# A change to a kernel

A Trainium2 kernel in raw Bass. Each change is traced through the code before it is run; then its result is given, and at the end why.

## The inputs

From the reference program:

~~~python
D_MODEL = 1024
BATCH = 1
SEQ = 1024
DEPTH = 2
PLE_DIM = 256
N_EVEN = (DEPTH + 1) // 2
N_ODD = DEPTH // 2
RMS_EPS = 1e-6
Q_BLOCK = 128
FOX_HEADS = 8
FOX_HEAD_DIM = 64
MLA_HEADS = 8
MLA_Q_LORA = 384
MLA_KV_LORA = 256
MLA_NOPE = 64
MLA_ROPE = 32
MLA_V = 64
ROPE_THETA = 10000.0
EVEN_SPLITS = (FOX_HEADS * FOX_HEAD_DIM, FOX_HEADS * FOX_HEAD_DIM, FOX_HEADS * FOX_HEAD_DIM,
               FOX_HEADS, MLA_Q_LORA, MLA_KV_LORA, MLA_ROPE)
EVEN_IN = sum(EVEN_SPLITS)
EVEN_MIX = FOX_HEADS * FOX_HEAD_DIM + MLA_HEADS * MLA_V
S5_CH = 512
S5_GROUP_CH = 16
S5_GROUPS = S5_CH // S5_GROUP_CH
S5_STATE = 64
GDN_HEADS = 4
GDN_HEAD_DIM = 128
GDN_W = GDN_HEADS * GDN_HEAD_DIM
GDN_CONV = 4
GDN_CHUNK = 64
ODD_SPLITS = (S5_CH, 3 * GDN_W, GDN_HEADS, GDN_HEADS, GDN_W)
ODD_IN = sum(ODD_SPLITS)
ODD_MIX = S5_CH + GDN_W
MOE_GROUPS = 4
MOE_PER_GROUP = 8
N_EXPERTS = MOE_GROUPS * MOE_PER_GROUP
MOE_TOP_K = 2
MOE_FF = 512
MOE_BLOCK = 128
~~~

The reference program's inputs, by name, type and shape:

~~~text
x: float32 [1, 1024, 1024]
p: float32 [2, 1, 1024, 256]
positions: int32 [1, 1024]
norm_mix: float32 [2, 1024]
norm_ffn: float32 [2, 1024]
ev_w_in: float32 [1, 1024, 2216]
fox_b_f: float32 [1, 8]
fox_q_norm: float32 [1, 64]
fox_k_norm: float32 [1, 64]
mla_q_a_norm: float32 [1, 384]
mla_w_q_up: float32 [1, 384, 768]
mla_kv_a_norm: float32 [1, 256]
mla_w_kv_up: float32 [1, 256, 1024]
mla_q_norm: float32 [1, 96]
mla_k_norm: float32 [1, 96]
ev_w_out: float32 [1, 1024, 1024]
od_w_in: float32 [1, 1024, 2568]
s5_a_re: float32 [1, 32, 64]
s5_a_im: float32 [1, 32, 64]
s5_b_re: float32 [1, 32, 64, 16]
s5_b_im: float32 [1, 32, 64, 16]
s5_c_re: float32 [1, 32, 16, 64]
s5_c_im: float32 [1, 32, 16, 64]
s5_d: float32 [1, 512]
s5_log_step: float32 [1, 32]
s5_w_glu: float32 [1, 512, 512]
s5_b_glu: float32 [1, 512]
gdn_conv_w: float32 [1, 4, 1536]
gdn_a_log: float32 [1, 4]
gdn_dt_bias: float32 [1, 4]
gdn_o_norm: float32 [1, 128]
od_w_out: float32 [1, 1024, 1024]
moe_w_group: float32 [2, 1024, 4]
moe_b_group: float32 [2, 4]
moe_w_expert: float32 [2, 1024, 32]
moe_b_expert: float32 [2, 32]
moe_w_gate: float32 [2, 32, 1024, 512]
moe_w_up: float32 [2, 32, 1024, 512]
moe_w_down: float32 [2, 32, 512, 1024]
ple_w_proj: float32 [2, 256, 1024]
ple_norm: float32 [2, 1024]
ple_w_gate: float32 [2, 1024, 1024]
ple_b_gate: float32 [2, 1024]
~~~

## The kernel

This version passes the check below. Parts that the changes do not touch are left out, as marked.

~~~python
from contextlib import ExitStack, contextmanager
import itertools
import math
import concourse.bass as bass
from concourse import mybir
F32 = mybir.dt.float32
BF16 = mybir.dt.bfloat16
I32 = mybir.dt.int32
U32 = mybir.dt.uint32
ALU = mybir.AluOpType
ACT = mybir.ActivationFunctionType
AX = mybir.AxisListType
P = 128
D = 1024
S = 1024
NT = S // P
KD = D // P
EPS = 1e-6
SLAB = 512
FOX_HEADS, FOX_HD = 8, 64
# ... lines 21 to 27 left out
NUMBER = itertools.count()
# ... lines 29 to 99 left out
def sbuf(nc, ctx, name, shape, dt=F32):
    return ctx.enter_context(nc.sbuf_tensor(f"{name}_{next(NUMBER)}", shape, dt))
def psum(nc, ctx, name, shape, dt=F32):
    return ctx.enter_context(nc.psum_tensor(f"{name}_{next(NUMBER)}", shape, dt))
def keep_busy(pe, c, bank, count):
    for _ in range(count):
        pe.matmul(bank[:, 0:P], c.ident[:], c.ident[:], start=True, stop=True)
def row(ap1d):
    return ap1d.rearrange("(a n) -> a n", a=1)
# ... lines 109 to 128 left out
def slab_of(w, first, width=SLAB):
    return w.rearrange("(k p) n -> p k n", p=P)[:, :, first:first + width]
# ... lines 131 to 133 left out
    half = MLA_ROPE // 2
# ... lines 135 to 146 left out
        self.rows, self.scale, self.q, self.k, self.v, self.out = rows, scale, q, k, v, out
def attention(nc, c, both, heads, pt, dv, xt, s5_t, loads):
# ... lines 149 to 158 left out
    with ExitStack() as ctx:
# ... lines 160 to 171 left out
        with stage(nc, "qk_turned", "qk_act", "qk_dve", "scored", "maxed", "exped", "low0_turned", "low1_turned",
# ... lines 173 to 306 left out
            def _(act):
# ... lines 308 to 313 left out
                def exp(n, u):
# ... lines 315 to 322 left out
                    act.activation(probs[:, u, n % 2, 0:(i + 1) * P], bank(n, u), ACT.Exp, bias=nmax[:, n % 2, u:u + 1],
                                   accum_out=total[:, (n // NT) % 2, i, u:u + 1]).then_inc(exped, 1)
# ... lines 325 to 429 left out
    step(dve.scalar_tensor_tensor(out=s, in0=s, scalar=2.0, in1=z, op0=ALU.mult, op1=ALU.mult))
# ... lines 431 to 437 left out
        step(dve.scalar_tensor_tensor(out=angle, in0=turns, scalar=-part, in1=angle, op0=ALU.mult, op1=ALU.add))
# ... lines 439 to 444 left out
    half = MLA_ROPE // 2
# ... lines 446 to 459 left out
    with nc.allow_non_contiguous_dma(reason="weights' column slabs and short rows"):
        for tile, view in loads:
# ... lines 462 to 464 left out
def even_projections(nc, c, t, j, layer, h, xt, room, fq, fk, fv, queries, keys, values, selected, joint):
# ... lines 466 to 476 left out
    normed = flat(keys)[:, 0:2 * D].rearrange("p (a n) -> p a n", a=2)
    gain_x, junk = flat(keys)[:, 2 * D:3 * D], flat(keys)[:, 3 * D:4 * D]
    half = MLA_ROPE // 2
    angle, turns, quarter = [flat(values)[:, D + a * NT * half:D + (a + 1) * NT * half].rearrange("p (t n) -> p t n", t=NT) for a in range(3)]
# ... lines 481 to 487 left out
    scale = FOX_HD ** -0.5
    with scope(joint) as ctx:
# ... lines 490 to 497 left out
        bias = sbuf(nc, ctx, "bias", [P, FOX_HEADS])
        pos_i = sbuf(nc, ctx, "pos_i", [P, NT], I32)
        pos, inv = sbuf(nc, ctx, "pos", [P, NT]), sbuf(nc, ctx, "inv", [P, half])
        ms, rms, rstd = [sbuf(nc, ctx, n, [P, NT]) for n in ("ms", "rms", "rstd")]
# ... lines 502 to 509 left out
        acc = psum(nc, ctx, "acc", [P, 4, SLAB])
# ... lines 511 to 727 left out
                step = Steps(dve, e["vec_steps"])
# ... lines 729 to 826 left out
def even_mixer(nc, c, t, h, layer, r, xt, s5_t, after):
    j = layer // 2
    wide = NT * MLA_HEADS * (MLA_HD + MLA_V), NT * FOX_HEADS * FOX_ROWS, NT * MLA_HEADS * MLA_HD, NT * FOX_HEADS * FOX_ROWS, NT * FOX_HEADS * FOX_HD
    with ExitStack() as ctx:
# ... lines 831 to 838 left out
        def pair(heads, p):
            two = heads.rearrange("p t h d -> p t (h d)")
# ... lines 841 to 850 left out
        slabs = [x.rearrange("p (k n) -> p k n", k=KD) for x in (flat_fv, place[:, 0:KD * SLAB])]
        attention(nc, c, (fox, mla), FOX_HEADS, probs_t, MLA_V, xt, s5_t, [(slabs[0], slab_of(t["ev_w_out"][j], 0))])
        m = place[:, 0:NT * D].rearrange("p (t d) -> p t d", t=NT)
        mt = place[:, NT * D:(NT + 2) * D].rearrange("p (a k n) -> p a k n", a=2, k=KD)
        mixed_t = [pair(heads, p) for heads in (fq, queries) for p in range(KD // 2)]
        ch = Choice(nc, ctx)
        spare = sbuf(nc, ctx, "spare", [P, D // 2])[:]
        normed, gains = m[:, 4:7], m[:, 7]
# ... lines 859 to 866 stand in the diff
def constants(nc, ctx):
    c = Constants()
    c.ident, c.ones, c.upto, c.before, c.causal = [
        sbuf(nc, ctx, n, [P, P]) for n in ("ident", "ones", "upto", "before", "causal")]
    c.ident16, c.causal16 = [sbuf(nc, ctx, n, [P, P], BF16) for n in ("ident16", "causal16")]
    c.slots_in = nc.dram_tensor("slots_in", (EXPERTS * REGION + P, D), F32).ap()
# ... lines 873 to 878 stand in the diff
    c.y_out = [ctx.enter_context(nc.semaphore(f"y_out{n}")) for n in range(2)]
    c.h_kept = nc.dram_tensor("h_kept", (S, D), F32).ap()
    return c
GROUPS, PER_GROUP, FF = 4, 8, 512
EXPERTS = GROUPS * PER_GROUP
REGION = S + P // 2
# ... lines 885 to 891 stand in the diff
        self.q, self.row, self.rows, self.slot = q, row, rows, slot
def expert_units():
    heavies, lights = list(range(FIXED, HEAVY)), list(range(HEAVY, EXPERTS))
    ranks, units = list(range(FIXED)), [[Part(q, 0, P)] for q in range(FIXED)]
    trios, pairs = len(heavies) // 2, (len(lights) - len(heavies) // 2) // 2
    assert 2 * trios == len(heavies) and trios + 2 * pairs == len(lights)
    def pair():
        q = len(ranks)
        ranks.extend([lights.pop(0), lights.pop(0)])
        units.append([Part(q, 0, 2 * QUAD), Part(q + 1, 2 * QUAD, 2 * QUAD)])
    for n in range(pairs - 1):
        pair()
    for n in range(trios):
        q = len(ranks)
        ranks += [heavies.pop(0), heavies.pop(0), lights.pop(0)]
        units += [[Part(q, 0, 3 * QUAD), Part(q + 2, 3 * QUAD, QUAD)],
                  [Part(q + 1, 0, 3 * QUAD), Part(q + 2, 3 * QUAD, QUAD, QUAD)]]
    pair()
    return ranks, units
def slots_of_rank(rank):
    return P if rank < FIXED else 3 * QUAD if rank < HEAVY else 2 * QUAD
def weight_order(units):
    order = [(kind, q) for q in range(FIXED) for kind in range(3)]
    last = {}
    for n in range(len(units) + 1):
        for kind, unit in ((0, n), (2, n - 1), (1, n)):
            if 0 <= unit < len(units):
                for part in units[unit]:
                    if (kind, part.q) not in order:
                        order.append((kind, part.q))
                    last[kind, part.q] = unit
    free = {place: (-1, place) for place in range(RING)}
    places = []
    for kind, q in order:
        place = min(free, key=free.get)
        places.append(place)
        free[place] = (3 * last[kind, q] + (1, 3, 5)[kind], 0)
    return order, places, last
class DeltaEnd:
    def __init__(self, o, z, turned, squares):
        self.o, self.z, self.turned, self.squares = o, z, turned, squares
class Choice:
    def __init__(self, nc, ctx):
        self.hot, self.pos = [sbuf(nc, ctx, n, shape) for n, shape in (("hot", [P, NT, 2, EXPERTS]), ("pos", [P, NT, EXPERTS]))]
# ... lines 936 to 942 stand in the diff
    RANK = 2 * EXPERTS
    RING_M = m.shape[1]
    with ExitStack() as ctx:
        if gains is None:
            gains = sbuf(nc, ctx, "gains", [P, D])[:]
        w = sbuf(nc, ctx, "w", [P, KD, ROUTES])
        bias = sbuf(nc, ctx, "bias", [P, ROUTES])
        ms, rms, rstd = [sbuf(nc, ctx, n, [P, NT]) for n in ("ms", "rms", "rstd")]
        half_ms = sbuf(nc, ctx, "half_ms", [P, NT, 2])
        gain_col = sbuf(nc, ctx, "gain_col", [P, KD])
# ... lines 953 to 967 left out
        key, key_col, above, at, earlier, weighted = [gains[E, n * EXPERTS:(n + 1) * EXPERTS] for n in range(6)]
        cap_wide, over_wide, place_wide = [gains[E, n * P:(n + 1) * P] for n in (2, 3, 4)]
        exceeds = gains[E, 5 * P:5 * P + NT]
        starts, over, blocks = [gains[0:1, 6 * P + n * EXPERTS:6 * P + (n + 1) * EXPERTS] for n in range(3)]
        acc = psum(nc, ctx, "acc", [P, 2, SLAB])
# ... lines 973 to 982 stand in the diff
            scattered, before = c.scattered, list(c.scattered_before)
# ... lines 984 to 1002 stand in the diff
                    sp.dma_start(tile, view).then_inc(z["own_in"], 16)
                clear_used(sp)
                for n in range(RING_M):
# ... lines 1006 to 1011 stand in the diff
                def turn_o(i):
                    pe.wait_ge(z["o_scaled"], i + 1)
                    if i:
                        pe.wait_ge(z["o_copied"], i)
                    for k in range(GDN_HEADS):
                        last = pe.transpose(o_bank[:, k * P:(k + 1) * P], delta.o[:, i, k, :], c.ident[:])
                    last.then_inc(z["o_turned"], 1)
# ... lines 1019 to 1026 stand in the diff
                        last = pe.matmul(acc[:, n, :], columns(k, i), slabs[n][:, k, :], start=(k == 0), stop=(k == KD - 1), skip_group_check=True)
                    if ks[-1] == KD - 1:
                        last.then_inc(z["products"], 1)
                def turn(i, n):
                    pe.wait_ge(z["added"], 2 * i + n + 1)
                    if i:
                        pe.wait_ge((z["copied_act"], z["copied_dve"])[n], i)
                    for k in range(4 * n, 4 * n + 4):
                        last = pe.transpose(turned[:, n, (k % 4) * P:(k % 4 + 1) * P], h[:, i, k * P:(k + 1) * P], c.ident[:])
                    last.then_inc(z["turns"], 1)
                def score(i, n):
                    if i == 0 and n == 0:
                        pe.wait_ge(z["router_scaled"], 1)
                    if i >= 2 and n == 0:
                        pe.wait_ge(z["placed"], i - 1)
                    pe.wait_ge((z["copied_act"], z["copied_dve"])[n], i + 1)
                    for k in range(4 * n, 4 * n + 4):
                        last = pe.matmul(scores[:, i % 2, 0:ROUTES], mt[:, i % 2, k, :], w[:, k, :], start=(k == 0), stop=(k == KD - 1))
                    if n == 1:
                        last.then_inc(z["scored"], 1)
                def rank_tokens(i):
                    pe.wait_ge(z["taken_two"], i + 1)
# ... lines 1049 to 1060 stand in the diff
                        score(i - 1, 1)
                    product(i, 1, range(0, 4))
                    turn(i, 0)
                    product(i, 1, range(4, 6))
                    if i:
                        rank_tokens(i - 1)
                    product(i, 1, range(6, KD))
                    if delta is not None and i + 1 < NT:
                        turn_o(i + 1)
                score(NT - 1, 0)
# ... lines 1071 to 1077 stand in the diff
                pe.matmul(acc[:, 0, EXPERTS:2 * EXPERTS], c.ones[:], prefix[:, NT % 2, :], start=True, stop=True).then_inc(z["ranked"], 1)
                keep_busy(pe, c, o_bank, 8)
                pe.wait_ge(z["sorted_at"], 1)
                pe.matmul(acc[0:1, 1, E], over_col[:], at, start=True, stop=True)
                pe.matmul(acc[0:1, 1, EXPERTS:2 * EXPERTS], index_col[:], at, start=True, stop=True).then_inc(z["tabled"], 1)
                pe.wait_ge(z["positions"], 1)
                pe.matmul(turned[E, 0, E], place_wide[:, E], c.ident[E, E], start=True, stop=True).then_inc(z["positions_turned"], 1)
# ... lines 1085 to 1091 stand in the diff
                    act.wait_ge(z["o_means"], i + 1)
                    act.activation(o_rms[:, i % 2, :], o_ms[:, i % 2, :], ACT.Sqrt).then_inc(z["o_roots"], 1)
                def copy_o(i):
                    act.wait_ge(z["o_turned"], i + 1)
                    if i >= 2:
                        act.wait_ge(z["products"], 2 * (i - 1))
                    act.activation(delta.turned[:, i % 2], o_bank[:].rearrange("p (k n) -> p k n", k=GDN_HEADS), ACT.Copy).then_inc(z["o_copied"], 1)
                def copy(i):
                    act.wait_ge(z["turns"], 2 * i + 1)
                    if i >= 2:
                        act.wait_ge(z["scored"], i - 1)
                    act.activation(mt[:, i % 2, 0:4, :], turned[:, 0, :].rearrange("p (k n) -> p k n", k=4), ACT.Copy).then_inc(z["copied_act"], 1)
# ... lines 1104 to 1118 stand in the diff
                    square(i, 0)
                    copy(i)
                    if delta is not None and i + 1 < NT:
# ... lines 1122 to 1129 stand in the diff
            @block.vector
            def _(dve):
                step = Steps(dve, z["vec_steps"])
                def scale_o(i):
                    x, u = delta.o[:, i], i % 2
# ... lines 1135 to 1142 left out
                def add(i, n):
                    half = slice(n * SLAB, (n + 1) * SLAB)
                    if n == 0 and i % 2 == 0:
                        dve.wait_ge(residual_in[i // 2], 16)
                    dve.wait_ge(z["products"], 2 * i + n + 1)
                    dve.tensor_tensor(h[:, i, half], h[:, i, half], acc[:, n, :], ALU.add).then_inc(z["added"], 1)
                def spread(i):
                    dve.wait_ge(z["squares"], 2 * i + 2)
                    dve.tensor_scalar(ms[:, i:i + 1], half_ms[:, i, 0:1], half_ms[:, i, 1:2], EPS, ALU.add, ALU.add).then_inc(z["means"], 1)
# ... lines 1152 to 1160 stand in the diff
                    dve.wait_ge(z["router_in"], 80)
                    dve.tensor_tensor(w[:], w[:], gain_col[:].unsqueeze(2).to_broadcast([P, KD, ROUTES]), ALU.mult).then_inc(z["router_scaled"], 1)
                def copy(i):
                    dve.wait_ge(z["turns"], 2 * i + 2)
                    if i >= 2:
                        dve.wait_ge(z["scored"], i - 1)
                    dve.tensor_copy(mt[:, i % 2, 4:8, :], turned[:, 1, :].rearrange("p (k n) -> p k n", k=4)).then_inc(z["copied_dve"], 1)
# ... lines 1168 to 1174 left out
                def choose(i):
                    one = slice(i, i + 1)
                    dve.wait_ge(z["scored"], i + 1)
                    step(dve.scalar_tensor_tensor(out=logits[:, i, :], in0=scores[:, i % 2, 0:ROUTES], scalar=rstd[:, one], in1=bias[:],
                                                  op0=ALU.mult, op1=ALU.add))
                    group, expert = logits[:, i, 0:GROUPS], logits[:, i, GROUPS:ROUTES]
# ... lines 1181 to 1190 left out
                    dve.tensor_tensor(both[:, i % 2, :], ch.hot[:, i, 0, :], ch.hot[:, i, 1, :], ALU.add).then_inc(z["taken_two"], 1)
                    dve.wait_ge(z["taken_two"], i + 1)
# ... lines 1193 to 1195 left out
                    else:
                        ins.then_inc(z["counted"], 1)
                def place(i):
                    dve.wait_ge(z["ranked"], i + 1)
# ... lines 1200 to 1202 left out
                    dve.tensor_copy(r.slots[:, :, i], dest[:]).then_inc(z["placed"], 1)
                    dve.wait_ge(z["placed"], i + 1)
# ... lines 1205 to 1210 left out
                dve.wait_ge(z["iota_done"], 5)
                for out, number in ((prio, index), (prio_col, index_col)):
                    step(dve.tensor_scalar(out[:], number[:], -1.0, float(FIXED), ALU.mult, ALU.add))
                    step(dve.tensor_scalar(out[:], out[:], 0.0, FIRST, ALU.max, ALU.mult))
                    step(dve.tensor_tensor(out[:], out[:], number[:], ALU.subtract))
                for i in range(NT):
# ... lines 1217 to 1226 stand in the diff
                    if i == 0:
                        scale_router()
                    copy(i)
# ... lines 1230 to 1236 stand in the diff
                dve.tensor_tensor(g1[:], logits[:, :, 0:GROUPS], wide(gmax, GROUPS), ALU.subtract).then_inc(z["shifted"], 1)
                dve.wait_ge(z["ranked"], NT + 1)
                counts = acc[E, 0, 0:1]
                step(dve.scalar_tensor_tensor(out=key, in0=acc[E, 0, EXPERTS:2 * EXPERTS], scalar=float(EXPERTS), in1=prio[E, :],
# ... lines 1241 to 1251 left out
                dve.tensor_tensor(at, rank_at[E, :], rank[:].to_broadcast([EXPERTS, EXPERTS]), ALU.is_equal).then_inc(z["sorted_at"], 1)
                dve.wait_ge(z["sorted_at"], 1)
                step(dve.tensor_tensor(weighted, at, index[E, :], ALU.mult))
                step(dve.tensor_reduce(position[:], weighted, AX.X, ALU.add))
                dve.tensor_copy(cap_wide, cap_col[:].to_broadcast([EXPERTS, P]))
# ... lines 1257 to 1264 stand in the diff
                step(dve.tensor_tensor_scan(blocks, c.ones[0:1, E], over, 0.0, ALU.mult, ALU.add))
                step(dve.tensor_copy(r.table[:, 1, E], over))
                step(dve.tensor_copy(r.table[:, 1, EXPERTS:EXPERTS + 1], blocks[:, EXPERTS - 1:EXPERTS]))
                step(dve.tensor_tensor(blocks, blocks, over, ALU.subtract))
                step(dve.tensor_copy(r.table[:, 2, E], blocks))
                dve.wait_ge(z["positions_turned"], 1)
                dve.tensor_tensor(earlier, place_wide[:, E], turned[E, 0, E], ALU.is_lt).then_inc(z["earlier_made"], 1)
                step(dve.tensor_scalar(ch.near[:], index[:], float(P - REGION), None, ALU.mult))
                dve.wait_ge(z["spread_out"], 1)
# ... lines 1274 to 1278 left out
            def _(pool):
                for out, pattern, start in ((rev, [[-1, EXPERTS]], EXPERTS), (index, [[1, EXPERTS]], 0), (base, [[REGION, EXPERTS]], 0)):
                    pool.iota(out[:], pattern=pattern, base=start, channel_multiplier=0,
                              allow_small_or_imprecise_dtypes=True).then_inc(z["iota_done"], 1)
                pool.iota(bounds[:], pattern=[[P, NT]], base=0, channel_multiplier=0,
                          allow_small_or_imprecise_dtypes=True).then_inc(z["iota_done"], 1)
                pool.iota(index_col[:], pattern=[[0, 1]], base=0, channel_multiplier=1,
                          allow_small_or_imprecise_dtypes=True).then_inc(z["iota_done"], 1)
# ... lines 1287 to 1294 stand in the diff
                            out=c.slots_in, out_offset=bass.IndirectOffsetOnAxis(ap=r.slots[:, k, i:i + 1].bitcast(U32), axis=0),
                            in_=m[:, i % RING_M, :], in_offset=None).then_inc(scattered[i % RING_M], 16)
def expert_weights(t, layer):
    return (t["moe_w_gate"][layer].rearrange("e (p k) n -> e p k n", p=P),
            t["moe_w_up"][layer].rearrange("e (p k) n -> e p k n", p=P),
            t["moe_w_down"][layer].rearrange("e (k p) n -> e p k n", p=P))
def load_expert_weights(sp, views, tiles, e, sems):
    for view, tile, sem in zip(views, tiles, sems):
        sp.dma_start(tile, view[e]).then_inc(sem, 16)
def overflow_blocks(nc, c, t, layer, r, ring, m, end, joint):
    views = expert_weights(t, layer)
    KF = FF // P
    turned, pg, pu, py, _ = end.banks
    first_done = end.done
    with scope(joint) as ctx:
# ... lines 1310 to 1315 left out
        with stage(nc, "loaded", "x_turned", "x_copied", "gated", "silued", "upped", "hidden", "h_turned",
# ... lines 1317 to 1320 left out
            def each_block(eng, body, last=None):
                any_more = eng.value_load(r.table[0:1, 1, EXPERTS:EXPERTS + 1], min_val=0, max_val=EXPERTS)
                with eng.If(any_more > 0):
                    for sem, value in first_done:
                        eng.wait_ge(sem, value)
                    with eng.Fori(0, EXPERTS) as q:
                        more = eng.value_load(r.table[0:1, 1, bass.ds(q, 1)], min_val=0, max_val=NT)
                        before = eng.value_load(r.table[0:1, 2, bass.ds(q, 1)], min_val=0, max_val=EXPERTS)
# ... lines 1329 to 1372 left out
            def _(act):
                def body(q, j, x):
# ... lines 1375 to 1377 left out
                    act.activation(y, py[:], ACT.Copy).then_inc(y_ready, 1)
# ... lines 1379 to 1393 left out
def first_blocks(nc, c, t, layer, r, ch, ring, preloaded, place, joint):
    views = expert_weights(t, layer)
    KF = FF // P
    _, units = expert_units()
    UNITS = len(units)
    tiles, places, last_user = weight_order(units)
    at_tile = {tile: n for n, tile in enumerate(tiles)}
    arrivals = [sum(len(units[m]) for m in range(n % 2, n + 1, 2)) for n in range(UNITS)]
    with scope(joint) as ctx:
# ... lines 1403 to 1410 left out
        py = psum(nc, ctx, "py", [P, 2 * SLAB])
        with stage(nc, *[f"tile{n}_in" for n in range(RING)], "x_turned", "x_copied", "gated", "silued", "upped", "hidden", "h_turned",
# ... lines 1413 to 1417 left out
            x_before = [layer * 16 * sum(len(units[m]) for m in range(a + 2, UNITS, 2)) for a in range(2)]
            def weights_of(kind, q):
                return ring[places[at_tile[kind, q]]].rearrange("p (k n) -> p k n", k=KF if kind == 2 else KD)
# ... lines 1421 to 1433 stand in the diff
                    before = [x for x in range(n) if places[x] == places[n]]
                    if before:
                        used, by = tiles[before[-1]][0], last_user[tiles[before[-1]]]
                        sp.wait_ge((gated, upped, downed)[used], (2 if used == 2 else 1) * (by + 1))
                    sp.dma_start(ring[places[n]].rearrange("p (k n) -> p k n", k=KF if kind == 2 else KD),
                                 views[kind][expert[q]]).then_inc(tile_in[places[n]], 16)
                clear_used(sp)
                last_expert.update(expert)
            def last_rows(sp):
# ... lines 1443 to 1445 left out
                for x in units[n]:
                    sp.dma_start(c.slots_out[bass.ds(last_expert[x.q] * P + x.slot, x.rows), :], y[x.row:x.row + x.rows, n % 2]).then_inc(last_out, 16)
            @block.gpsimd
            def _(pool):
                expert = {q: q for q in range(FIXED)}
                def rows_in(n):
                    for x in units[n]:
                        if x.q not in expert:
                            expert[x.q] = pool.value_load(r.table[0:1, 3, x.q:x.q + 1], min_val=0, max_val=EXPERTS - 1)
                        pool.dma_start(xb[x.row:x.row + x.rows, n % 2], c.slots_in[bass.ds(expert[x.q] * REGION + x.slot, x.rows), :]).then_inc(x_in[n % 2], 16)
# ... lines 1456 to 1518 left out
            def _(act):
# ... lines 1520 to 1529 left out
                expert = {q: q for q in range(FIXED)}
# ... lines 1531 to 1594 left out
            for n, tile in enumerate(tiles):
                kind, by = tile[0], last_user[tile]
# ... lines 1597 to 1605 left out
def routing(nc, ctx):
    r = Routing()
    r.weights = sbuf(nc, ctx, "weights", [P, 2, NT])
    r.slots, r.results = [sbuf(nc, ctx, n, [P, 2, NT], I32) for n in ("slots", "results")]
    r.table = sbuf(nc, ctx, "table", [1, 5, EXPERTS + 1], I32)
    return r
def preloads(t, layer, ring):
    views = expert_weights(t, layer)
    _, units = expert_units()
# ... lines 1615 to 1620 stand in the diff
class ExpertsEnd:
    def __init__(self, banks, done, free_at, units, last_rows):
        self.banks, self.done, self.free_at, self.units, self.last_rows = banks, done, free_at, units, last_rows
def moe(nc, c, t, layer, h, r, ch, ring, preloaded, m, kept, after):
# ... lines 1625 to 1628 left out
        overflow_blocks(nc, c, t, layer, r, [ring[n] for n in kept], m, end, joint)
# ... lines 1630 to 1639 left out
        self.junk = self.pt
        self.wg = [ring[n].rearrange("p (k n) -> p k n", k=KD) for n in self.gate_place]
        self.proj = [ring[n].rearrange("p (t n) -> p t n", t=NT) for n in self.proj_place]
        self.normed = m[:, 0:2]
        self.pin = m[:, 0:2].rearrange("p a d -> p (a d)").rearrange("p (t d) -> p t d", t=NT)
        self.gains, self.bias = m[:, 4], m[:, 5]
        later = after.later.rearrange("p k n -> p (k n)").rearrange("p (a b d) -> p a b d", a=2, b=2)
        self.rows = [m[:, 2:4], m[:, 6:8], later[:, 0], later[:, 1]]
        self.next_normed, self.next_gains = m[:, 2:4], m[:, 6]
        self.ms, self.rms, self.rstd, self.next_ms, self.next_rms, self.next_rstd = [
            sbuf(nc, joint.memory, n, [P, NT]) for n in ("ms", "rms", "rstd", "next_ms", "next_rms", "next_rstd")]
        turned, pg, pu, py, ph = end.banks
        self.turned = [turned, py]
        self.acc = [psum(nc, joint.memory, "acc", [P, SLAB]), pg, pu, ph]
# ... lines 1654 to 1676 left out
def layer_embedding(nc, c, t, h, layer, r, e, end, after, joint):
    KE = 256 // P
    out_dram, xt, next_gain, loads = after.out_dram, after.xt, after.next_gain, after.loads
    wp, wg, bias, gains, pt, normed, rows, proj, gate = e.wp, e.wg, e.bias, e.gains, e.pt, e.normed, e.rows, e.proj, e.gate
    ms, rms, rstd, next_ms, next_rms, next_rstd = e.ms, e.rms, e.rstd, e.next_ms, e.next_rms, e.next_rstd
    turned, acc, pin, next_normed, next_gains = e.turned, e.acc, e.pin, e.next_normed, e.next_gains
    units = [(i, n) for i in range(NT) for n in range(2)]
    UNITS = len(units)
    rows_in, rows_before = c.rows_in, layer * 32 * NT // 4
    with stage(nc, "p_turned", "p_copied", "projected",
# ... lines 1687 to 1864 left out
        def _(dve):
# ... lines 1866 to 1875 left out
            def scale(i):
# ... lines 1877 to 1960 left out
PAIRS = S5_GROUPS // 2
# ... lines 1962 to 1965 left out
def complex_times(dve, step, out_re, out_im, a_re, a_im, b_re, b_im, tmp, conj=False, negated=False):
    sub, add = (ALU.add, ALU.subtract) if conj or negated else (ALU.subtract, ALU.add)
# ... lines 1968 to 1973 left out
def s5_powers(nc, c, t, j, q, bpow, joint, products, evacuate):
    W = [P, PAIRS]
    with scope(joint) as ctx:
        rows = sbuf(nc, ctx, "rows", [PAIRS, 3, P])
        steps = sbuf(nc, ctx, "steps", [PAIRS, 2])
        (lre, lim, dt, theta, quarter, turns, mag, mag8, a_re, a_im, n_re, den, g_re, g_im, u_re, u_im, w0, w1, w2, w3) = [
            sbuf(nc, ctx, f"s5v{n}", W) for n in range(20)]
# ... lines 1981 to 2091 left out
def s5_columns(nc, c, xt, w, gbz, u, early, middle, joint):
    half = (ODD_IN - OD_G) // 2
    places = ((early, 0, half, OD_G), (middle, 0, half, OD_G + half), (early, 1, S5_CH, OD_U))
    with scope(joint) as ctx:
        acc = psum(nc, ctx, "acc", [P, 4, SLAB])
# ... lines 2097 to 2318 left out
def s5_glu(nc, c, t, j, y, hgt, sig, out_t, joint):
    KC = S5_CH // P
    with scope(joint) as ctx:
        w = sbuf(nc, ctx, "w", [P, KC, S5_CH])
        bias = sbuf(nc, ctx, "bias", [P, KC])
        pt = psum(nc, ctx, "pt", [P, 2, SLAB])
        units = [(m, n) for m in range(KC) for n in range(2)]
# ... lines 2326 to 2375 left out
GDN_HEADS, GDN_HD, GDN_CONV, GDN_CHUNK = 4, 128, 4, 64
GDN_W = GDN_HEADS * GDN_HD
OD_SPLITS = (S5_CH, 3 * GDN_W, GDN_HEADS, GDN_HEADS, GDN_W)
OD_U, OD_QKV, OD_G, OD_BETA, OD_Z, ODD_IN = [sum(OD_SPLITS[:n]) for n in range(6)]
ALL_HEADS = [P, GDN_HEADS, GDN_HD]
LEVELS = 6
def delta_inputs(nc, c, xt, w, conv_w, slabs, squares, qkv, sums, sums_out, joint):
# ... lines 2383 to 2386 left out
    with scope(joint) as ctx:
# ... lines 2388 to 2392 left out
        acc = psum(nc, ctx, "acc", [P, 4, SLAB])
        tokens = psum(nc, ctx, "tokens", [P, 2 * SLAB])
        with stage(nc, "slab0_in", "slab1_in", "taps_in", "taps_turned", "taps_out", "products", "copied", "convolved",
# ... lines 2396 to 2471 left out
            def _(dve):
# ... lines 2473 to 2490 left out
                def scale(m):
# ... lines 2492 to 2511 left out
def gdn_masks(nc, c, k, joint):
    C = GDN_CHUNK
    wide = k.levels
    with stage(nc, "zeroed", "chosen", joint=joint) as (block, (zeroed, chosen)):
        @block.gpsimd
        def _(pool):
            pool.memset(wide[:], 0.0).then_inc(zeroed, 1)
            pool.wait_ge(zeroed, 1)
            count = 0
# ... lines 2521 to 2528 left out
            for level in range(LEVELS):
                b = 1 << level
                view = wide[:, level, :].rearrange("p (n h r) -> p n h r", h=2, r=b)[:, :, 1, :]
# ... lines 2532 to 2537 left out
def gdn_gates(nc, c, t, j, gb, g, joint):
    shape = [P, NT, GDN_HEADS]
    with scope(joint) as ctx:
        a_log = sbuf(nc, ctx, "a_log", [P, GDN_HEADS])
        bias = sbuf(nc, ctx, "bias", [P, GDN_HEADS])
# ... lines 2543 to 2577 left out
def gdn_prepare(nc, c, g, k, qkv, wt, qt, intra_t, scratch):
# ... lines 2579 to 2582 left out
    with ExitStack() as ctx:
# ... lines 2584 to 2594 left out
        with stage(nc, *names) as (block, sems):
# ... lines 2596 to 2807 left out
            def _(pool):
                def spread_out(i):
# ... lines 2810 to 2927 left out
def odd_mixer(nc, c, t, h, layer, r, xt, s5_t, after):
    j = layer // 2
    w_in = t["od_w_in"][j]
    with ExitStack() as ctx:
# ... lines 2932 to 2942 left out
        def tiles(block4):
# ... lines 2944 to 2946 left out
        with ExitStack() as heads:
# ... lines 2948 to 2952 left out
            gains = sbuf(nc, heads, "gains", [P, GDN_HD])
# ... lines 2954 to 2965 left out
            slab0 = slab_place(work[:, 8:12])
            gdn_scan(nc, c, g, qkv, wt, qt, intra_t, o, gbz[:, :, OD_Z - OD_G:], gains[:], [(slab0, slab_of(t["od_w_out"][j], 0))])
            room, m, slab1 = xt[:, 0:4].rearrange("p k n -> p (k n)"), work[:, 0:NT], slab_place(work[:, 0:4])
            turned = room[:, 0:D].rearrange("p (a k n) -> p a k n", a=2, k=GDN_HEADS)
            mt = room[:, D:3 * D].rearrange("p (a k n) -> p a k n", a=2, k=KD)
            delta = DeltaEnd(o, gbz[:, :, OD_Z - OD_G:], turned, room[:, 3 * D:3 * D + GDN_W].rearrange("p (h d) -> p h d", h=GDN_HEADS))
            own = sbuf(nc, heads, "own", [P, 2, KD * FF])
            ch = Choice(nc, heads)
# ... lines 2974 to 2980 stand in the diff
          "mla_q_a_norm", "mla_w_q_up", "mla_kv_a_norm", "mla_w_kv_up", "mla_q_norm", "mla_k_norm", "ev_w_out",
          "od_w_in", "s5_a_re", "s5_a_im", "s5_b_re", "s5_b_im", "s5_c_re", "s5_c_im", "s5_d", "s5_log_step",
          "s5_w_glu", "s5_b_glu", "gdn_conv_w", "gdn_a_log", "gdn_dt_bias", "gdn_o_norm", "od_w_out",
          "moe_w_group", "moe_b_group", "moe_w_expert", "moe_b_expert", "moe_w_gate", "moe_w_up", "moe_w_down",
# ... lines 2985 to 2992 left out
        half = (ODD_IN - OD_G) // 2
# ... lines 2994 to 2997 left out
def kernel(**inputs):
# ... lines 2999 to 3003 left out
    arrays, views = {}, {}
    for name in INPUTS:
        a = _np.ascontiguousarray(inputs[name])
        arrays[f"in_{name}_dram"] = a
        views[name] = nc.dram_tensor(f"in_{name}_dram", a.shape, _mybir.dt.from_np(a.dtype), kind="ExternalInput").ap()
# ... lines 3009 to 3012 left out
~~~

## The check

Each version is built for the chip and then run in the instruction-level simulator with its race detector on. The run must end, and the outputs must be finite and agree with the reference within bounds. A version can fail by a data race, a semaphore race, a deadlock, NaN or inf, wrong values, a read of memory that it has not written, or a refusal by the build. The simulator fills memory that was never written with NaN and refuses most reads of bytes that still belong to an earlier tile.

## Change 1, to the kernel above

~~~diff
--- before.py
+++ after.py
@@ -859,8 +859,8 @@
         own = [xt[:, 4 * n:4 * n + 4].rearrange("p k n -> p (k n)") for n in range(2)]
         behind = [place[:, NT * D + n * KD * FF:NT * D + (n + 1) * KD * FF] for n in (1, 2, 0)]
         ring = own + [flat_fk, s5_t.rearrange("p k n -> p (k n)"), flat_fv] + behind
-        mixer_end(nc, c, t, layer, h, t["x"][0], lambda k, i: mixed_t[k][:, i], slabs, [(slabs[1], slab_of(t["ev_w_out"][j], SLAB))], m, normed, mt, spare,
-                  preloads(t, layer, ring), 4, r, ch, gains=gains)
+        mixer_end(nc, c, t, layer, h, t["x"][0], lambda k, i: mixed_t[k][:, i], slabs, slab_of(t["ev_w_out"][j], SLAB), m, normed, mt, spare,
+                  preloads(t, layer, ring), 4, listed(ring), r, ch, gains=gains)
         moe(nc, c, t, layer, h, r, ch, ring, EARLY, m, (0, 1, 3), after)
 class Constants:
     pass
@@ -873,6 +873,7 @@
     c.slots_out = nc.dram_tensor("slots_out", ((2 * EXPERTS + NT) * P, D), F32).ap()
     c.scattered = [ctx.enter_context(nc.semaphore(f"scattered{n}")) for n in range(4)]
     c.scattered_before = [0] * 4
+    c.listed_in = [ctx.enter_context(nc.semaphore(f"listed_in{n}")) for n in range(LISTED)]
     c.rows_in = [ctx.enter_context(nc.semaphore(f"rows_in{n}")) for n in range(4)]
     c.x_in = [ctx.enter_context(nc.semaphore(f"x_in{n}")) for n in range(2)]
     c.first_in = [ctx.enter_context(nc.semaphore(f"first_in{n}_{next(NUMBER)}")) for n in range(2)]
@@ -885,7 +886,7 @@
 ROUTES = GROUPS + EXPERTS
 HEAVY, FIXED, FIRST = 18, 2, 1e5
 RING = 8
-EARLY = 6
+EARLY, LISTED = 6, 2
 QUAD = P // 4
 class Part:
     def __init__(self, q, row, rows, slot=0):
@@ -936,7 +937,7 @@
         self.limit, self.shift, self.near = [sbuf(nc, ctx, n, [P, EXPERTS]) for n in ("limit", "shift", "near")]
         self.groups = sbuf(nc, ctx, "groups", [P, NT, GROUPS])
         self.second = sbuf(nc, ctx, "second", [P, NT])
-def mixer_end(nc, c, t, layer, h, residual, columns, slabs, slab_loads, first_rows, m, mt, spare, own_loads, early_loads, r, ch, delta=None, gains=None):
+def mixer_end(nc, c, t, layer, h, residual, columns, slabs, last_slab, first_rows, m, mt, spare, own_loads, early_loads, listed_loads, r, ch, delta=None, gains=None):
     ranks, units = expert_units()
     caps = [slots_of_rank(rank) for rank in ranks]
     E = slice(0, EXPERTS)
@@ -973,10 +974,11 @@
         turned = psum(nc, ctx, "turned", [P, 2, SLAB])
         scores = psum(nc, ctx, "scores", [P, 2, SLAB])
         o_bank = psum(nc, ctx, "o_bank", [P, SLAB])
-        names = ("residual0_in", "residual1_in", "residual2_in", "residual3_in", "slabs_in", "router_in", "gain_in", "own_in", "iota_done",
+        junk = psum(nc, ctx, "junk", [P, SLAB])
+        names = ("residual0_in", "residual1_in", "residual2_in", "residual3_in", "slab_head_in", "slab_tail_in", "router_in", "gain_in", "own_in", "iota_done",
                  "o_means", "o_roots", "o_scaled", "o_turned", "o_copied", "products", "added", "squares", "means",
-                 "roots", "rstd_made", "normed", "scaled", "router_scaled", "turns", "copied_act", "copied_dve", "scored", "taken_two", "ranked", "placed", "counted", "shifted",
-                 "exped", "sorted_at", "tabled", "positions", "positions_turned", "earlier_made", "spread_out", "vec_steps")
+                 "roots", "rstd_made", "gained", "normed", "scaled", "router_scaled", "turns", "copied_act", "copied_dve", "scored", "taken_two", "ranked", "placed", "counted", "shifted",
+                 "exped", "sorted_at", "tabled", "listed", "positions", "positions_turned", "earlier_made", "spread_out", "vec_steps")
         with stage(nc, *names) as (block, sems):
             z = dict(zip(names, sems))
             residual_in = [z[f"residual{n}_in"] for n in range(4)]
@@ -984,19 +986,12 @@
             c.scattered_before = [at + 32 * len(range(n, NT, RING_M)) for n, at in enumerate(before[:RING_M])] + before[RING_M:]
             @block.sync
             def _(sp):
-                with nc.allow_non_contiguous_dma(reason="router weights, short rows, column slabs"):
-                    for tile, view in slab_loads:
-                        sp.dma_start(tile, view).then_inc(z["slabs_in"], 16)
-                    sp.dma_start(h[:, 0:2], residual.rearrange("(t p) d -> p t d", p=P)[:, 0:2]).then_inc(residual_in[0], 16)
-                    for n in range(1, 4):
-                        two = slice(2 * n, 2 * n + 2)
-                        sp.dma_start(h[:, two], residual.rearrange("(t p) d -> p t d", p=P)[:, two]).then_inc(residual_in[n], 16)
-                    sp.dma_start(gains, row(t["norm_ffn"][layer]).to_broadcast([P, D])).then_inc(z["gain_in"], 16)
-                    sp.dma_start(gain_col[:], t["norm_ffn"][layer].rearrange("(k p) -> p k", p=P)).then_inc(z["router_in"], 16)
-                    sp.dma_start(w[:, :, 0:GROUPS], t["moe_w_group"][layer].rearrange("(k p) n -> p k n", p=P)).then_inc(z["router_in"], 16)
-                    sp.dma_start(w[:, :, GROUPS:ROUTES], t["moe_w_expert"][layer].rearrange("(k p) n -> p k n", p=P)).then_inc(z["router_in"], 16)
-                    sp.dma_start(bias[:, 0:GROUPS], row(t["moe_b_group"][layer]).to_broadcast([P, GROUPS])).then_inc(z["router_in"], 16)
-                    sp.dma_start(bias[:, GROUPS:ROUTES], row(t["moe_b_expert"][layer]).to_broadcast([P, EXPERTS])).then_inc(z["router_in"], 16)
+                with nc.allow_non_contiguous_dma(reason="column slabs"):
+                    sp.dma_start(slabs[1][:, 0:4], last_slab[:, 0:4]).then_inc(z["slab_head_in"], 16)
+                    sp.dma_start(slabs[1][:, 4:8], last_slab[:, 4:8]).then_inc(z["slab_tail_in"], 16)
+                for n in range(4):
+                    two = slice(2 * n, 2 * n + 2)
+                    sp.dma_start(h[:, two], residual.rearrange("(t p) d -> p t d", p=P)[:, two]).then_inc(residual_in[n], 16)
                 for n, (tile, view) in enumerate(own_loads):
                     if n >= early_loads:
                         sp.wait_ge(z["products"], 2 * NT - 1 if n == early_loads else 2 * NT)
@@ -1006,6 +1001,11 @@
                     sp.wait_ge(scattered[n], c.scattered_before[n])
                 for n in range(2):
                     sp.dma_start(first_rows[:, n, :], c.slots_in[n * REGION:n * REGION + P, :]).then_inc(c.first_in[n], 16)
+                views = expert_weights(t, layer)
+                sp.wait_ge(z["listed"], 1)
+                for n, (tile, kind, q) in enumerate(listed_loads):
+                    expert = sp.value_load(r.table[0:1, 3, q:q + 1], min_val=0, max_val=EXPERTS - 1)
+                    sp.dma_start(tile, views[kind][expert]).then_inc(c.listed_in[n], 16)
                 sp.wait_ge(z["own_in"], 16 * len(own_loads))
             @block.tensor
             def _(pe):
@@ -1019,8 +1019,10 @@
                 def product(i, n, ks):
                     if i and ks[0] == 0:
                         pe.wait_ge(z["added"], 2 * (i - 1) + n + 1)
-                    if i == 0 and n == 1 and ks[0] == 0 and slab_loads:
-                        pe.wait_ge(z["slabs_in"], 16 * len(slab_loads))
+                    if i == 0 and n == 1 and ks[0] == 0:
+                        pe.wait_ge(z["slab_head_in"], 16)
+                    if i == 0 and n == 1 and ks[0] == 4:
+                        pe.wait_ge(z["slab_tail_in"], 16)
                     if delta is not None and n == 0 and ks[0] == KD // 2:
                         pe.wait_ge(z["o_copied"], i + 1)
                     for k in ks:
@@ -1049,12 +1051,12 @@
                     out = scores[:, i % 2, RANK:RANK + EXPERTS]
                     pe.matmul(out, c.before[:], both[:, i % 2, :], start=True, stop=False)
                     pe.matmul(out, c.ones[:], prefix[:, i % 2, :], start=False, stop=True).then_inc(z["ranked"], 1)
-                if delta is not None:
-                    turn_o(0)
                 for i in range(NT):
                     product(i, 0, range(0, 4))
                     if i:
                         turn(i - 1, 1)
+                    elif delta is not None:
+                        turn_o(0)
                     product(i, 0, range(4, KD))
                     if i:
                         score(i - 1, 0)
@@ -1071,7 +1073,7 @@
                 turn(NT - 1, 1)
                 keep_busy(pe, c, o_bank, 5)
                 score(NT - 1, 1)
-                keep_busy(pe, c, o_bank, 24)
+                keep_busy(pe, c, o_bank, 16)
                 rank_tokens(NT - 1)
                 pe.wait_ge(z["counted"], 1)
                 pe.matmul(acc[E, 0, 0:1], prefix[:, NT % 2, :], c.ones[:, 0:1], start=True, stop=True)
@@ -1085,7 +1087,7 @@
                 pe.matmul(turned[:, 1, E], cap_wide, c.ident[E, E], start=True, stop=True)
                 pe.wait_ge(z["earlier_made"], 1)
                 pe.matmul(turned[:, 1, EXPERTS:2 * EXPERTS], over_wide, earlier, start=True, stop=True).then_inc(z["spread_out"], 1)
-                keep_busy(pe, c, o_bank, 10)
+                keep_busy(pe, c, o_bank, 5)
             @block.scalar
             def _(act):
                 def root_o(i):
@@ -1104,15 +1106,22 @@
                 def square(i, n):
                     half = slice(n * SLAB, (n + 1) * SLAB)
                     act.wait_ge(z["added"], 2 * i + n + 1)
-                    if n == 0 and i >= RING_M:
-                        act.wait_ge(scattered[i % RING_M], before[i % RING_M] + 32 * (i // RING_M))
-                    act.activation(m[:, i % RING_M, half], h[:, i, half], ACT.Square, scale=1.0 / math.sqrt(D), accum_out=half_ms[:, i, n:n + 1]).then_inc(z["squares"], 1)
+                    if 2 * i + n:
+                        act.wait_ge(z["squares"], 2 * i + n)
+                    act.activation(junk[:], h[:, i, half], ACT.Square, scale=1.0 / math.sqrt(D), accum_out=half_ms[:, i, n:n + 1]).then_inc(z["squares"], 1)
                 def root(i):
                     act.wait_ge(z["means"], i + 1)
                     act.activation(rms[:, i:i + 1], ms[:, i:i + 1], ACT.Sqrt).then_inc(z["roots"], 1)
                 if delta is not None:
                     root_o(0)
                     copy_o(0)
+                with nc.allow_non_contiguous_dma(reason="router weights, short rows"):
+                    act.dma_start(gains, row(t["norm_ffn"][layer]).to_broadcast([P, D])).then_inc(z["gain_in"], 16)
+                    act.dma_start(gain_col[:], t["norm_ffn"][layer].rearrange("(k p) -> p k", p=P)).then_inc(z["router_in"], 16)
+                    act.dma_start(w[:, :, 0:GROUPS], t["moe_w_group"][layer].rearrange("(k p) n -> p k n", p=P)).then_inc(z["router_in"], 16)
+                    act.dma_start(w[:, :, GROUPS:ROUTES], t["moe_w_expert"][layer].rearrange("(k p) n -> p k n", p=P)).then_inc(z["router_in"], 16)
+                    act.dma_start(bias[:, 0:GROUPS], row(t["moe_b_group"][layer]).to_broadcast([P, GROUPS])).then_inc(z["router_in"], 16)
+                    act.dma_start(bias[:, GROUPS:ROUTES], row(t["moe_b_expert"][layer]).to_broadcast([P, EXPERTS])).then_inc(z["router_in"], 16)
                 for i in range(NT):
                     if delta is not None and i + 1 < NT:
                         root_o(i + 1)
@@ -1122,8 +1131,9 @@
                         copy_o(i + 1)
                     square(i, 1)
                     root(i)
+                act.wait_ge(z["gained"], 2)
                 act.wait_ge(z["rstd_made"], NT)
-                act.activation(m[:, (NT - 1) % RING_M, :], h[:, NT - 1, :], ACT.Copy, scale=rstd[:, NT - 1:NT]).then_inc(z["normed"], 1)
+                act.activation(m[:, (NT - 1) % RING_M, :], m[:, (NT - 1) % RING_M, :], ACT.Copy, scale=rstd[:, NT - 1:NT]).then_inc(z["normed"], 1)
                 act.wait_ge(z["shifted"], 1)
                 act.activation(ch.groups[:], g1[:], ACT.Exp).then_inc(z["exped"], 1)
                 act.activation(ch.second[:], den[:], ACT.Exp).then_inc(z["exped"], 1)
@@ -1152,9 +1162,16 @@
                     dve.wait_ge(z["roots"], i + 1)
                     dve.reciprocal(rstd[:, i:i + 1], rms[:, i:i + 1]).then_inc(z["rstd_made"], 1)
                     dve.wait_ge(z["rstd_made"], i + 1)
+                def gain_last(n):
+                    i, half = NT - 1, slice(n * SLAB, (n + 1) * SLAB)
+                    if n == 0:
+                        dve.wait_ge(scattered[i % RING_M], before[i % RING_M] + 32 * (i // RING_M))
+                    dve.tensor_tensor(m[:, i % RING_M, half], h[:, i, half], gains[:, half], ALU.mult).then_inc(z["gained"], 1)
                 def scale(i):
                     if i == 0:
                         dve.wait_ge(z["gain_in"], 16)
+                    if i >= RING_M:
+                        dve.wait_ge(scattered[i % RING_M], before[i % RING_M] + 32 * (i // RING_M))
                     dve.scalar_tensor_tensor(out=m[:, i % RING_M, :], in0=h[:, i, :], scalar=rstd[:, i:i + 1], in1=gains[:],
                                              op0=ALU.mult, op1=ALU.mult).then_inc(z["scaled"], 1)
                 def scale_router():
@@ -1217,10 +1234,14 @@
                     if delta is not None and i + 1 < NT:
                         scale_o(i + 1)
                     add(i, 0)
+                    if i == NT - 1:
+                        gain_last(0)
                     if i:
                         choose(i - 1)
                         place(i - 1)
                     add(i, 1)
+                    if i == NT - 1:
+                        gain_last(1)
                     if i < NT - 1:
                         spread(i)
                         scale(i)
@@ -1230,7 +1251,7 @@
                 spread(NT - 1)
                 choose(NT - 1)
                 place(NT - 1)
-                dve.wait_ge(z["scaled"], NT)
+                dve.wait_ge(z["gained"], 2)
                 def wide(x, n):
                     return x[:].unsqueeze(2).to_broadcast([P, NT, n])
                 step(dve.tensor_tensor(den[:], top2[:], top1[:], ALU.subtract))
@@ -1257,8 +1278,8 @@
                 dve.tensor_copy(over_wide, over_col[:].to_broadcast([EXPERTS, P]))
                 dve.tensor_copy(place_wide, position[:].to_broadcast([EXPERTS, P])).then_inc(z["positions"], 1)
                 dve.wait_ge(z["tabled"], 1)
+                dve.tensor_copy(r.table[:, 3, E], acc[0:1, 1, EXPERTS:2 * EXPERTS]).then_inc(z["listed"], 1)
                 step(dve.tensor_copy(over, acc[0:1, 1, E]))
-                step(dve.tensor_copy(r.table[:, 3, E], acc[0:1, 1, EXPERTS:2 * EXPERTS]))
                 step(dve.scalar_tensor_tensor(out=starts, in0=acc[0:1, 1, EXPERTS:2 * EXPERTS], scalar=float(REGION), in1=cap_at[0:1, :],
                                               op0=ALU.mult, op1=ALU.add))
                 step(dve.tensor_copy(r.table[:, 4, E], starts))
@@ -1287,8 +1308,6 @@
                 for i in range(NT):
                     if i == NT - 1:
                         pool.wait_ge(z["normed"], 1)
-                        pool.tensor_tensor(m[:, i % RING_M, :], m[:, i % RING_M, :], gains[:], ALU.mult).then_inc(z["scaled"], 1)
-                        pool.wait_ge(z["scaled"], NT)
                     pool.wait_ge(z["placed"], i + 1)
                     for k in range(2):
                         pool.indirect_dma_start(
@@ -1421,13 +1440,15 @@
             def wait_weights(pe, kind, unit):
                 for part in units[unit]:
                     n = at_tile[kind, part.q]
-                    if n >= preloaded:
-                        pe.wait_ge(tile_in[places[n]], 16 * places[preloaded:n + 1].count(places[n]))
+                    if n >= preloaded + LISTED:
+                        pe.wait_ge(tile_in[places[n]], 16 * places[preloaded + LISTED:n + 1].count(places[n]))
+                    elif n >= preloaded:
+                        pe.wait_ge(c.listed_in[n - preloaded], 16 * (layer + 1))
             last_expert = {}
             @block.sync
             def _(sp):
                 expert = {}
-                for n in range(preloaded, len(tiles)):
+                for n in range(preloaded + LISTED, len(tiles)):
                     kind, q = tiles[n]
                     if q not in expert:
                         expert[q] = q if q < FIXED else sp.value_load(r.table[0:1, 3, q:q + 1], min_val=0, max_val=EXPERTS - 1)
@@ -1615,6 +1636,10 @@
     tiles, places, _ = weight_order(units)
     return [(ring[places[n]].rearrange("p (k n) -> p k n", k=FF // P if kind == 2 else KD), views[kind][q])
             for n, (kind, q) in enumerate(tiles[0:EARLY])]
+def listed(ring):
+    _, units = expert_units()
+    tiles, places, _ = weight_order(units)
+    return [(ring[places[n]].rearrange("p (k n) -> p k n", k=FF // P if tiles[n][0] == 2 else KD), *tiles[n]) for n in range(EARLY, EARLY + LISTED)]
 class After:
     def __init__(self, out_dram, xt, later, next_gain=None, loads=()):
         self.out_dram, self.xt, self.later, self.next_gain, self.loads = out_dram, xt, later, next_gain, loads
@@ -2974,7 +2999,7 @@
             places = [gdn_t[:], work[:, 8:12], s5_t, xt[:, 4:8], gbz[:], xt[:, 0:4]]
             ring = [own[:, n] for n in range(2)] + [x.rearrange("p a n -> p (a n)")[:, 0:KD * FF] for x in places]
             mixer_end(nc, c, t, layer, h, c.h_kept, lambda k, i: s5_t[:, k, i * P:(i + 1) * P] if k < 4 else turned[:, i % 2, k - 4, :],
-                      [slab0, slab1], [(slab1, slab_of(t["od_w_out"][j], SLAB))], m, m[:, 4:8], mt, room[:, 3 * D + GDN_W:], preloads(t, layer, ring), 3, r, ch, delta)
+                      [slab0, slab1], slab_of(t["od_w_out"][j], SLAB), m, m[:, 4:8], mt, room[:, 3 * D + GDN_W:], preloads(t, layer, ring), 3, listed(ring), r, ch, delta)
             moe(nc, c, t, layer, h, r, ch, ring, EARLY, m, (4, 5, 7), after)
 DEPTH = 2
 INPUTS = ("x", "p", "positions", "norm_mix", "norm_ffn", "ev_w_in", "fox_b_f", "fox_q_norm", "fox_k_norm",
~~~

### Trace

1. The hunks in order.
   - Even call: `last_slab` replaces the load list, and `listed(ring)` is added.
   - `constants`: two `listed_in` semaphores. `LISTED = 2`.
   - `mixer_end` signature changes. PSUM `junk` is added. Names `slab_head_in`, `slab_tail_in`, `gained`, `listed` are added and `slabs_in` is dropped.
   - sync: slab 1 loads in two halves, the gain and router loads leave, and listed loads are added.
   - PE: head and tail waits, `turn_o(0)` moved, fewer `keep_busy`.
   - ACT: squares go to `junk`, ACT issues the gain and router DMAs, the last row is scaled in place.
   - DVE: `gain_last`, a scatter wait in `scale`, `listed` on the table copy.
   - Pool: the last multiply is removed.
   - `first_blocks`: tiles from `preloaded + LISTED`. `listed` helper. Odd call.

2. Arguments. The even call gives `first_rows = m`, `m = normed` (`m[:, 4:7]`, so RING_M 3), `mt`, `spare`, preloads, 4, listed, `r`, `ch`. The odd call gives `m[:, 4:8]` (RING_M 4), 3, listed, `r`, `ch`, `delta`. Both line up with the new signature.

3. PSUM. `acc` 2 banks, `turned` 2, `scores` 2, `o_bank` 1 and `junk` 1 make 8 of 8. ACT alone touches `junk`, as fp32, which is legal for ScalarE. Successive squares write the same bytes; `act.wait_ge(z["squares"], 2 * i + n)` orders each behind the former. The first (0,0) has no wait, and (7,1) waits for 15. No bank is shared.

4. Slab halves. `product(0,1,range(0,4))` waits for head 16. `range(4,6)` has ks[0] = 4 and waits for tail 16. `range(6,KD)` follows on the same queue. Each half has its own semaphore, so neither count can be filled by the other DMA, the hazard that the Trainium skill's DMA page describes for shared semaphores.

5. Moved gain and router loads. `router_in` still receives 5 x 16 = 80, matching `dve.wait_ge(z["router_in"], 80)`; `gain_in` receives 16. ACT may issue plain DMAs. In the odd layer they follow `root_o(0)` and `copy_o(0)`. Can that lock? PE now runs `product(0,0,range(0,4))`, which reads columns k < 4 from `s5_t`, then `turn_o(0)`, which needs `o_scaled`, then the second half waits for `o_copied` 1. The ACT copy needs only `o_turned` 1. No edge returns to the gain loads, so there is no cycle.

6. Normalised-row ring. ACT no longer writes m in `square`, so its scatter wait moved to `scale`: `before + 32 * (i // RING_M)`. Even: i = 3 needs 32 on slot 0 (scatter of row 0); i = 6 needs 64 (rows 0 and 3); row 7 in `gain_last(0)` needs 64 on slot 1 (rows 1 and 4). Odd, above `before`: row 4 needs 32 on slot 0; row 7 needs 32 on slot 3. Row i−3 is placed in DVE trip i−2, before `scale(i)`, so DVE does not wait on itself. `gain_last(0)` in trip 7 needs row 4, placed in trip 5. The next scatter of a slot comes only after that overwrite, so the count is exact.

7. Last row. DVE writes `m` = h times gains in two halves, `gained` reaches 2, ACT waits for `gained` 2 and `rstd_made` 8, then scales in place and raises `normed`. Pool waits for `normed` 1 and `placed` 8. The scratch names `key` to `blocks` alias `gains`; the old wait was `scaled` NT, because Pool read gains. DVE is now the last reader, and `dve.wait_ge(z["gained"], 2)` precedes `step(dve.tensor_tensor(den...` and the scratch writes. `scaled` now ends at 7; no printed wait asks for 8. The hazard closes.

8. Which tiles are listed? `weight_order` begins with six tiles of ranks 0 and 1, places 0 to 5. At n = 2 come (0,2) and (0,3), with unit 2 holding q 2 and 3. Places 6 and 7 still have key -1, so they are taken in order. The loads are gate tiles with k = KD, and `views[kind][expert]` has the matching shape.

9. Table read. DVE writes `r.table[:, 3, E]` with `then_inc(z["listed"], 1)`; SP waits for 1, then loads entries 2 and 3. The write follows `tabled`. `starts` reads `acc`, not the table, so moving the copy loses no operand. SP waits for scatters before that; scatters depend on `normed` and `placed`, never on `listed`. No deadlock.

10. Consumers in `first_blocks`. Tiles 6 and 7 wait `c.listed_in[n - preloaded]` for 16 * (layer + 1): 16 in layer 0, 32 in layer 1, one increment of 16 per layer each. Later tiles count `places[8:n+1]`, matching the SP loop from 8. Reuse of places 6 and 7 still waits for `gated` of the last user through `before`. q 2 and 3 still enter `expert` through their up or down tiles, so `last_expert` stays as it was.

11. What lies under ring[6] and ring[7] when the listed DMA starts? Even: ring[7] is `place[:, NT*D:NT*D+4096]`, containing `mt` (2048 columns). The last `mt` read is `score(7,1)`, and `choose(7)` waits for `scored` 8 before `listed`. `spare` is its own tensor there. Odd: ring[6] is `gbz`, read as `delta.z` by `scale_o`, finished in trip 6. Ring[7] is `xt[:, 0:4]`, which is `room`: `turned`, `mt`, squares, and `spare = room[:, 3 * D + GDN_W:]`, columns 3584 to 4096. The first three are finished by `products` 16 and `scored` 8.

12. Is `spare` still read after `listed`? DVE afterwards reads `cap_at`, `index`, `turned` and the gains scratch, and ACT may read `g1` and `den`. The slices taken from `spare` stand in left-out lines 953 to 967. If `index` or `cap_at` lived there, `ch.near = index * ...` would race with the DMA in the odd layer only. Nothing orders those reads before the load. The printed lines neither place nor exclude them; the gains scratch is certainly elsewhere.

13. Forecast. All counted waits balance and the banks fit. The riskiest access is the listed DMA into odd ring[7] over `room`; `choose(7)`'s `scored` wait followed by `listed` closes it for `mt` and `turned`, while `spare` stays open for want of its lines. A race there would be the first failure, but no printed line establishes it, so a pass is forecast with moderate confidence.

Verdict before the run: it passes the check (chance of passing: 60 in 100).

### Result

The version failed with a data race.

~~~text
RaceCondition: Single-core race (core 0)
READ(h_9) without proper synchronization with prior op WRITE(h_9) which is DVE instruction #912, but this READ is only synchronized with DVE instructions through #909.
Prior Instruction I-6659 : DVE TensorTensor wait:S[products_194]>=15 out=[dt.float32@h_9_set+7168:[[8192, 128], [1, 512]]] in=[dt.float32@h_9_set+7168:[[8192, 128], [1, 512]], dt.float32@acc_174_set:[[1024, 128], [1, 512]]] op=AluOpType.add  update:S[added_195]++1
Current Instruction I-6661 : DVE TensorTensor wait:S[scattered1]>=64 out=[dt.float32@place_16_set+5120:[[28800, 128], [1, 512]]] in=[dt.float32@h_9_set+7168:[[8192, 128], [1, 512]], dt.float32@place_16_set+7168:[[28800, 128], [1, 512]]] op=AluOpType.mult  update:S[gained_200]++1
~~~

## Trying a fix

Step 7 traces the last row but not the read of `h` in `gain_last`. The message pairs two DVE instructions of trip 7. The prior one, `products` >= 15, is `add(7, 0)`: it writes `h_9` from 7168 = 7 * 1024 over 512 columns and raises `added` to 15. The current one, `scattered1` >= 64, is the multiply of `gain_last(0)`, reading those columns. Its scatter wait says nothing about that add, and queue order does not make the add's result visible. The change set this off by calling `gain_last(0)` directly after `add(i, 0)`. `gain_last(1)` has the same slip after `add(i, 1)`, which raises `added` to 16, and has no wait at all. A repair can wait for `added` 2 * i + n + 1. Inside `gain_last` one line serves both halves; the older `scale` is covered through `spread` and `squares`.

~~~diff
--- before.py
+++ after.py
@@ -1165,4 +1165,5 @@
                 def gain_last(n):
                     i, half = NT - 1, slice(n * SLAB, (n + 1) * SLAB)
+                    dve.wait_ge(z["added"], 2 * i + n + 1)
                     if n == 0:
                         dve.wait_ge(scattered[i % RING_M], before[i % RING_M] + 32 * (i // RING_M))
~~~

The new wait asks for 15 before the first half and 16 before the second. Each count is reached by the DVE add already issued just before, so the wait cannot lock and no semaphore total changes. Both reads of `h` then follow their writes. The remaining risk is a fault hidden by the first, above all the listed DMA into odd ring[7], which covers `spare`, whose users stand in left-out lines. A pass is more likely than not. Chance of passing: 76 in 100.

The patched version passed the check.

The run confirms that the one wait in `gain_last` removes the reported race and that no further fault showed; the patched version was not run on a chip. It cures the fault for both halves and adds no more order than needed: each multiply now waits for the add whose sum it reads. The race on odd ring[7] that the forecast held possible did not appear.

## Why change 1 failed

The deciding rule is the message's and the Trainium skill's alike: the VectorE page says that the DRAIN does not make a same-engine read after write safe. Before the change ACT read the last row of `h` after `rstd_made` 8, which follows both squares of row 7 and so both adds.

Chip harm is unclear (not run). The page measured a stale `[P, 1]` scalar and stale tail columns read straight after the write. Here the reader starts at column 0 of an equally long pattern, so those measurements do not settle it.

The trace in hindsight. Step 7 went wrong. It says "DVE writes `m` = h times gains in two halves" and asks only who writes `m` and who still reads `gains`. It never asks who wrote `h` just before.

The printed loop shows `add(i, 0)` directly followed by `gain_last(0)`, with no DVE wait on `added`. The printed `scale(i)` is different: `spread(i)` first waits for `squares`, and the ACT square waits for `added`. Comparing the two readers of `h` would have shown the missing link.

Step 13 is wrong to say that a race on the listed DMA would be the first failure: the race on `h` in `gain_last` came first. Step 11 leaves the even layer's ring[6] unexamined. The doubt over `spare` in step 12 concerns a layout that the patched version shares, and that version passed.

To carry over. When a change places a VectorE read directly behind the VectorE instruction that writes the same bytes, look for a wait on that writer's own semaphore or on an event that itself follows it; a wait on an unrelated event and queue order do not supply it.
